# A change to a kernel

A Trainium2 kernel in raw Bass. Each change is traced through the code before it is run; then its result is given, and at the end why.

## The inputs

From the reference program:

~~~python
D_MODEL = 1024
BATCH = 1
SEQ = 512
DEPTH = 1
GRID_W = 64
CTX_LEN = 256
D_MIX = D_MODEL
D_REC = D_MIX // 2
D_ATT = D_MIX - D_REC
HEAD_DIM = 64
N_ATT_HEADS = D_ATT // HEAD_DIM
N_REC_BLOCKS = 8
REC_BLOCK = D_REC // N_REC_BLOCKS
CONV_W = 4
CONV_PAD_LEFT = 2
LRU_C = 8.0
WIN_ROWS = 8
WIN_COLS = 16
D_FF = 2816
N_MOD = 9
RES_W_FFN = 0.5
EPS = 1e-6
NEG_INF = -1e30
C_RG = D_REC
C_Q = 2 * D_REC
C_K = C_Q + D_ATT
C_V = C_K + D_ATT
D_IN = C_V + D_ATT
kernel_name = "hybrid_rglru_natten_macaron_dit_layer"
_drawn_inputs = setup_inputs
def setup_inputs(seed: int = 0) -> dict:
    key = jax.random.key(seed)
    ks = jax.random.split(key, 24)
    nrm = jax.random.normal
    f32 = jnp.float32
    lam_u = jax.random.uniform(ks[20], (DEPTH, 2, D_REC), f32, 0.9, 0.999)
    a0 = lam_u ** (1.0 / LRU_C)
    return {
        "x": nrm(ks[0], (BATCH, SEQ, D_MODEL), f32),
        "c": nrm(ks[1], (BATCH, D_MODEL), f32),
        "ctx": nrm(ks[2], (BATCH, CTX_LEN, D_MODEL), f32),
        "c_ctx": nrm(ks[3], (D_MODEL,), f32),
        "w_mod": nrm(ks[4], (DEPTH, D_MODEL, N_MOD * D_MODEL), f32) * D_MODEL ** -0.5,
        "b_mod": nrm(ks[5], (DEPTH, N_MOD * D_MODEL), f32) * 0.02,
        "norm_pre": 1.0 + 0.05 * nrm(ks[6], (DEPTH, 3, D_MODEL), f32),
        "norm_post": 1.0 + 0.05 * nrm(ks[7], (DEPTH, 3, D_MODEL), f32),
        "ffn1_w_gu": nrm(ks[8], (DEPTH, D_MODEL, 2 * D_FF), f32) * D_MODEL ** -0.5,
        "ffn1_w_down": nrm(ks[9], (DEPTH, D_FF, D_MODEL), f32) * D_FF ** -0.5,
        "ffn2_w_gu": nrm(ks[10], (DEPTH, D_MODEL, 2 * D_FF), f32) * D_MODEL ** -0.5,
        "ffn2_w_down": nrm(ks[11], (DEPTH, D_FF, D_MODEL), f32) * D_FF ** -0.5,
        "w_in": nrm(ks[12], (DEPTH, D_MODEL, D_IN), f32) * D_MODEL ** -0.5,
        "w_out": nrm(ks[13], (DEPTH, D_MIX, D_MODEL), f32) * D_MIX ** -0.5,
        "conv_w": nrm(ks[14], (DEPTH, CONV_W, D_REC), f32) * CONV_W ** -0.5,
        "conv_b": nrm(ks[15], (DEPTH, D_REC), f32) * 0.02,
        "lru_wa": nrm(ks[16], (DEPTH, 2, N_REC_BLOCKS, REC_BLOCK, REC_BLOCK), f32) * REC_BLOCK ** -0.5,
        "lru_ba": nrm(ks[17], (DEPTH, 2, D_REC), f32) * 0.02,
        "lru_wx": nrm(ks[18], (DEPTH, 2, N_REC_BLOCKS, REC_BLOCK, REC_BLOCK), f32) * REC_BLOCK ** -0.5,
        "lru_bx": nrm(ks[19], (DEPTH, 2, D_REC), f32) * 0.02,
        "lru_lambda": jnp.log(a0) - jnp.log1p(-a0),
        "na_rpb": nrm(ks[21], (DEPTH, N_ATT_HEADS, 2 * WIN_ROWS - 1, 2 * WIN_COLS - 1), f32) * 0.1,
    }
def setup_inputs(seed=0):
    import zlib
    import numpy as np
    out = dict(_drawn_inputs(seed))
    spreads = {}
    factors = {'conv_b': 3.67, 'lru_ba': 49.223, 'lru_bx': 8.0, 'na_rpb': 50.909}
    for name, (base, spread) in spreads.items():
        noise = np.random.default_rng([zlib.crc32(name.encode()), seed]).standard_normal(out[name].shape)
        drawn = base * np.exp(spread * noise) if base else spread * noise
        out[name] = __import__('jax').numpy.asarray(drawn.astype(out[name].dtype))
    for name, factor in factors.items():
        out[name] = (out[name] * factor).astype(out[name].dtype)
    return out
~~~

## The kernel

This version passes the check below. Parts that the changes do not touch are left out, as marked.

~~~python
from contextlib import ExitStack
import concourse.bass as bass
from concourse import mybir
F32 = mybir.dt.float32
F32R = mybir.dt.float32r
ALU = mybir.AluOpType
ACT = mybir.ActivationFunctionType
AX_X = mybir.AxisListType.X
P = 128
D = 1024
KC = D // P
HALF_D = D // 2
LAT, CTX = 512, 256
TOK = LAT + CTX
NLT, NCT = LAT // P, CTX // P
NTT = NLT + NCT
FF = 2816
FC = FF // P
PAIRS = FC // 2 - 1
REC = 512
RC = REC // P
GRID_W, ROWS = 64, 8
NH, DH = 8, 64
HPAIRS = NH // 2
QCOLS = 16
KCOLS = 32
# ... lines 27 to 29 left out
UNITS = 2 * NBLK
# ... lines 31 to 46 left out
N_ALT, N_IN, N_OUT = 16, 20, 8
T_GATE = 2 * N_ALT
T_OUT = T_GATE + (N_IN - N_ALT)
# ... lines 50 to 65 left out
def mix_use(n):
    return MIX[n % SLOTS], U_MIX[MIX[n % SLOTS]] + n // SLOTS
# ... lines 68 to 71 left out
def build(nc, x, c, ctx_in, c_ctx, w_mod, b_mod, norm_pre, norm_post, w_gu1, w_dn1, w_gu2, w_dn2,
# ... lines 73 to 82 left out
    with ExitStack() as ctx:
        base = 16512
        ctx.enter_context(nc.sbuf_tensor("fence", [P, (229344 - base) // 4], F32))
        def at(name, off, shape, dt=F32):
            return nc.alloc_sbuf_tensor_at(name, shape, dt, offset=base + off)
        YX_O = 0
        HH_O = YX_O + 4 * NTT * D
        HL_O = HH_O + 4 * KC * TOK
        W_O = HL_O + 4 * KC * TOK
        M_O = W_O + 3 * SLOTS * 4 * D
        S_O = M_O + 62656
        YX = at("YX", YX_O, [P, NTT, D])
        HH = at("HH", HH_O, [P, KC, TOK], F32R)
        HL = at("HL", HL_O, [P, KC, TOK], F32R)
        WR = at("WR", W_O, [P, SLOTS, D])
        WH = at("WH", W_O + SLOTS * 4 * D, [P, SLOTS, D], F32R)
        WL = at("WL", W_O + 2 * SLOTS * 4 * D, [P, SLOTS, D], F32R)
        R1 = at("R1", M_O, [P, P])
        R2 = at("R2", M_O + 512, [P, P])
        ZERO = at("ZERO", M_O + 1024, [P, 256])
        LT = at("LT", M_O + 2048, [P, 6, 8])
# ... lines 104 to 109 stand in the diff
        MACC = at("MACC", M_O + 26624, [P, 2, 512])
        MH = at("MH", M_O + 30720, [P, 2, 512], F32R)
        ML = at("ML", M_O + 34816, [P, 2, 512], F32R)
        DIAG = at("DIAG", M_O + 18432, [P, 2, KC, P])
        XST = at("XST", M_O + 30720, [P, 2, D])
        GROW = at("GROW", M_O + 38912, [P, 2, D])
        YG = at("YG", M_O + 47104, [P, 2, D])
        DG = at("DG", M_O + 55296, [P, NTT, P])
        ONES = at("ONES", M_O + 59392, [P, P])
        Y2 = at("Y2", M_O + 18432, [P, NLT, D])
        DIAG2 = at("DIAG2", M_O + 55296, [P, 1, KC, P])
        XR = at("XR", M_O, [P, RC, PADW])
        T = at("T", M_O + 12416, [P, 3, SCANW])
        Q = at("Q", M_O + 21696, [P, HPAIRS, LAT])
        K = at("K", M_O + 29888, [P, HPAIRS, TOK])
# ... lines 125 to 139 left out
        BIAS3 = HHf[:, :, LAT:TOK]
        BIAS0 = HLf[:, :, LAT:TOK]
        BIASM = HLf[:, 2:6, 0:LAT]
        YR6 = at("YR6", M_O + 42176, [P, 6, LAT], F32R)
        YR7 = [at(f"YR7_{j}", HL_O + 4 * TOK * (6 + j), [P, LAT], F32R) for j in range(2)]
        YRH = [YR6[:, j, :] for j in range(4)]
# ... lines 146 to 151 stand in the diff
        PTH = at("PTH", M_O + 16512, [P, 2, LOCK + CTX], F32R)
        PTL = at("PTL", W_O + 3 * 4 * D, [P, 2, LOCK + CTX], F32R)
        JUNK5 = at("JUNK5", M_O + 16512, [P, D])
        ONES5 = at("ONES5", M_O + 20608, [P, P])
        MASK = at("MASK", M_O + 21120, [P, 3, KCOLS])
        qk_at = [W_O + 4 * 4 * D, W_O]
        QH = [at(f"QH{e}", qk_at[e], [P, LAT], F32R) for e in range(2)]
        QL = [at(f"QL{e}", qk_at[e] + 2048, [P, LAT], F32R) for e in range(2)]
        KH = [at(f"KH{e}", qk_at[e] + 4096, [P, TOK], F32R) for e in range(2)]
# ... lines 161 to 167 stand in the diff
            n = 4
            for v in shape[1:]:
# ... lines 170 to 173 left out
        IDENT = small("IDENT", [P, P])
# ... lines 175 to 184 left out
        RS = small("RS", [P, 32])
# ... lines 186 to 188 left out
        DEN = small("DEN", [P, UNITS])
        RDEN = small("RDEN", [P, UNITS])
        PS = ctx.enter_context(nc.psum_tensor("PS", [P, 8, 512], F32))
        def sem(name):
            return ctx.enter_context(nc.semaphore(name))
        landed, hi_made, lo_made, used = ([sem(f"{n}{i}") for i in range(SLOTS)]
                                          for n in ("landed", "hi_made", "lo_made", "used"))
        x_in = [sem(f"x_in{i}") for i in range(NTT)]
        xst_in = [sem(f"xst_in{i}") for i in range(2)]
        mod_in = [sem(f"mod_in{i}") for i in range(2)]
        c_in, rows_in, rpb_zeroed, rpb_put, rpb_spread, bias_in, gw_in, stored = (sem(n) for n in (
            "c_in", "rows_in", "rpb_zeroed", "rpb_put", "rpb_spread", "bias_in", "gw_in", "stored"))
        zero_set, ident_set, mhalf_set, y_zeroed, gw_zeroed, pads_zeroed, ones_set = (sem(n) for n in (
            "zero_set", "ident_set", "mhalf_set", "y_zeroed", "gw_zeroed", "pads_zeroed", "ones_set"))
        c_turned, rows_turned, c1_made, c2_made, cs_made, c4_hi, c4_made, lam_abs, lam_exp, logc_made = (sem(n) for n in (
            "c_turned", "rows_turned", "c1_made", "c2_made", "cs_made", "c4_hi", "c4_made", "lam_abs", "lam_exp", "logc_made"))
        mrow_act, mrow_dve, mod01_turned, mod01_made, a_made, mod_own, mod_hi, mod_lo, mod_red, mod_made, mod78_made = (
            sem(n) for n in ("mrow_act", "mrow_dve", "mod01_turned", "mod01_made", "a_made", "mod_own", "mod_hi",
                             "mod_lo", "mod_red", "mod_made", "mod78_made"))
        sq_pre, sq_post, rstd_pre, rstd_post, pool_own, dve_own = (sem(n) for n in (
            "sq_pre", "sq_post", "rstd_pre", "rstd_post", "pool_own", "dve_own"))
        dg_made, turned, h_hi, h_32, h_lo, h_lo_c = (sem(n) for n in (
            "dg_made", "turned", "h_hi", "h_32", "h_lo", "h_lo_c"))
        silu_made, au_made, a_hi, a_lo = ([sem(f"{n}{r}") for r in range(2)] for n in (
            "silu_made", "au_made", "a_hi", "a_lo"))
        y_ready, y_added, diag_made, grow_ps, grow_made, ysum, yg_pool, yg_dve, resid, onesr_set = (sem(n) for n in (
            "y_ready", "y_added", "diag_made", "grow_ps", "grow_made", "ysum", "yg_pool", "yg_dve", "resid",
# ... lines 216 to 234 stand in the diff
            ntok = TOK if n == 0 else LAT
            return ntok, 2 * ntok // P, n * (FC // 2), n * (PAIRS + 1) * 2 * NTT
        def added_before(n):
            return n * PAIRS * 2 * NTT
# ... lines 239 to 243 left out
        def _(sp):
# ... lines 245 to 266 left out
            def ffn_loads(n, w_gu, w_dn, uses, B, A, Dn):
# ... lines 268 to 287 left out
                def pair(i, last, spread=False):
                    if not last:
                        up(B, i + 2, i * 2 + 4)
                    elif n == 0:
                        mix_load(0)
                        mix_load(1)
                    down(i + 1, i * 2 + 2)
                    if not last:
                        up(A, i + 2, i * 2 + 5)
                    elif n == 0:
                        mix_load(2)
                        mix_load(3)
                    if n == 0:
                        for q in (2, 3):
                            sp.wait_ge(mod_own, i * 16 + 4 * q - 4)
                            mod_load(i, q)
                        if not last:
                            for q in (0, 1):
                                sp.wait_ge(mod_own, i * 16 + 4 * q + 12)
                                mod_load(i + 1, q)
                    if spread:
                        spread_bias(i)
# ... lines 310 to 363 left out
        def _(act):
# ... lines 365 to 370 left out
            def square(src, junk, col, done):
# ... lines 372 to 374 left out
                nc.scalar.activation(junk, src, ACT.Square, scale=D ** -0.5, accum_out=SS[:, col:col + 1]).then_inc(done, 1)
            def h_full(n):
                for k in range(KC):
                    b = 2 * (k % 4)
# ... lines 379 to 388 stand in the diff
                    if PRE_T[n] == NTT:
                        ins = nc.scalar.activation(h32(n, k)[:, LAT:TOK], PS[:, b + 1, 0:CTX], ACT.Identity,
                                                   bias=MOD[:, m, 1:2], scale=APRE[:, k, 1:2])
                    ins.then_inc(h_32, 1)
            def ffn(n, uses, B, A, Dn):
                ntok, nj, cb, yb = ffn_counts(n)
                nh = len(token_halves(ntok))
                def silu(r, cnt, bank):
                    g = (A, B)[r][0]
                    act.wait_ge(used[g], cnt + uses[g] - cb)
# ... lines 399 to 402 left out
                def high(r, cnt):
                    act.wait_ge(au_made[r], cnt)
                    nc.scalar.activation(AH[:, r, 0:ntok], SG[:, r, 0:ntok], ACT.Copy).then_inc(a_hi[r], 1)
                def tiles(slots, use):
                    for s in slots:
                        make_hi(s, uses[s] + use)
                def pair(i, whole):
                    if n == 0:
                        act.wait_ge(mod_own, i * 16 + 16)
                        nc.scalar.activation(MH[:, :, :], MACC[:, :, :], ACT.Copy).then_inc(mod_hi, 1)
                    silu(1, i + cb + 2, 0)
                    if whole:
                        tiles(B, i + 2)
                    act.wait_ge(y_ready, i * nj + yb + nj)
                    high(1, i + cb + 2)
                    tiles(Dn, i + 1)
                    silu(0, i + cb + 2, 4)
                    if whole:
                        tiles(A, i + 2)
                    high(0, i + cb + 2)
# ... lines 423 to 433 left out
            def grow_out(n, dsts):
                act.wait_ge(grow_ps, n + 1)
                for dst, bank in dsts:
                    ins = nc.scalar.activation(dst.rearrange("p (a n) -> p a n", a=2), PS[:, bank:bank + 2, :], ACT.Copy)
                ins.then_inc(grow_made, 1)
# ... lines 439 to 500 left out
            def rec_unit(r):
# ... lines 502 to 507 left out
                nc.scalar.activation(T[:, 1, :].rearrange("p (h w) -> p h w", h=2), PS[:, 6:8, 0:HSW],
                                     ACT.Sigmoid, bias=C2[:, R_BX + j:R_BX + j + 1]).then_inc(x_sig, 1)
                act.wait_ge(r_sig, r + 1)
# ... lines 511 to 516 left out
            for n in range(N_IN):
# ... lines 518 to 522 left out
                if n >= N_ALT:
                    if n == N_ALT:
                        act.wait_ge(scanned, 2 * RC)
# ... lines 526 to 528 left out
            for j in range(10):
                act.wait_ge(vt, j + 1)
                nc.scalar.activation(v_hi(j, slice(0, LAT)), PS[:, j % 4, :], ACT.Copy).then_inc(vt_hi, 1)
# ... lines 532 to 539 stand in the diff
                    act.wait_ge(maxed, ub + u + 1)
                    if u >= 2:
                        act.wait_ge(pt_ps, ub + u - 1)
                    nc.scalar.activation(PR[:, u % 2, :], PS[:, u % 2, :], ACT.Exp, bias=NMX[:, u % UNITS:u % UNITS + 1],
                                         accum_out=DEN[:, u % UNITS:u % UNITS + 1]).then_inc(exps, 1)
                def transposed_hi(u):
                    act.wait_ge(pt_ps, ub + u + 1)
                    if u >= 2:
                        act.wait_ge(pv, ub + u - 1)
# ... lines 549 to 554 stand in the diff
                exponentials(1)
                for u in range(2 * UNITS):
# ... lines 557 to 562 left out
            act.wait_ge(pv, HPAIRS * UNITS)
# ... lines 564 to 573 left out
        def _(pool):
# ... lines 575 to 579 left out
            def make_lo(s, u):
                pool.wait_ge(hi_made[s], u - RAW[s] + 1)
                nc.gpsimd.tensor_tensor(WL[:, s, :], WR[:, s, :], WH[:, s, :].bitcast(F32),
                                        ALU.subtract).then_inc(lo_made[s], 1)
            def rstd(col, t, ready, cnt, done):
# ... lines 585 to 590 stand in the diff
                    nc.gpsimd.tensor_tensor(HL[:, k, LAT:TOK], h32(n, k)[:, LAT:TOK], HH[:, k, LAT:TOK].bitcast(F32),
                                            ALU.subtract).then_inc(h_lo_c, 1)
            def ffn(n, uses, B, A, Dn):
                def tiles(slots, use):
# ... lines 595 to 599 left out
                with pool.Fori(0, PAIRS if n == 0 else PAIRS - 1, 1) as i:
                    tiles(B, i + 2)
                    tiles(Dn, i + 1)
                    tiles(A, i + 2)
                if n == 1:
                    tiles(Dn, PAIRS)
            def post(n):
                for t in range(POST_T[n] + 1):
                    if n != 1 and t < POST_T[n] and t % 2 == 0:
                        pool.wait_ge(ysum, t + 1 + (NTT if n == 2 else 0))
                        if t == 0:
                            pool.wait_ge(grow_made, n + 1)
                        else:
                            pool.wait_ge(resid, POST_N[n] + t - 1)
                        nc.gpsimd.tensor_tensor(YG[:, 0, :], y_acc(n // 2, t), GROW[:, 0 if t < NLT else 1, :],
                                                ALU.mult).then_inc(yg_pool, 1)
# ... lines 616 to 622 stand in the diff
                                    pattern=[[-1, P]], channel_multiplier=1).then_inc(ident_set, 1)
# ... lines 624 to 631 stand in the diff
                make_lo(s, U_FFN1[s])
            pool.wait_ge(turned, KC)
# ... lines 634 to 641 left out
            pool.wait_ge(h_lo, 2 * KC)
            pool.wait_ge(h_lo_c, 2 * KC)
# ... lines 644 to 649 left out
            pool.wait_ge(scanned, 2 * RC)
            nc.gpsimd.memset(ONES5[:, :], 1.0).then_inc(ones_set, 1)
# ... lines 652 to 658 left out
            window(1, 0, 32, 7, 8, -1)
# ... lines 660 to 671 stand in the diff
                if p >= 2:
                    pool.wait_ge(scores, UNITS * (p - 1))
                else:
                    for s in ((4, 5), (0, 1))[e]:
                        pool.wait_ge(lo_made[s], mix_use((35, T_OUT + 3)[e])[1] - RAW[s] + 1)
                nc.gpsimd.tensor_copy(QH[e][:, :], Q[:, p, :])
                nc.gpsimd.tensor_copy(KH[e][:, :], K[:, p, :]).then_inc(qk_hi, 1)
                pool.wait_ge(qk_hi, p + 1)
                nc.gpsimd.tensor_tensor(QL[e][:, :], Q[:, p, :], QH[e][:, :].bitcast(F32), ALU.subtract)
# ... lines 681 to 692 stand in the diff
            post(1)
            for s in B2 + A2:
                make_lo(s, U_FFN2[s])
            pool.wait_ge(turned, 3 * KC)
            nc.gpsimd.memset(Y2[:, :, :], 0.0).then_inc(y_zeroed, 1)
            nc.gpsimd.memset(ONES[:, :], 1.0).then_inc(ones_set, 1)
# ... lines 699 to 701 left out
        def _(pe):
            def turn(n, chunks):
                last = PRE_T[n] - 1
                def part(k, tiles):
                    for t in tiles:
                        bank, col = (2 * (k % 4), t) if t < NLT else (2 * (k % 4) + 1, t - NLT)
                        pe.wait_ge(dg_made, PRE_N[n] + t + 1)
# ... lines 709 to 712 left out
                for k in early:
                    if n == 1 and k == 2:
                        pe.wait_ge(ysum, NTT)
# ... lines 716 to 741 left out
            def ffn(n, uses, B, A, Dn):
                ntok, nj, cb, yb = ffn_counts(n)
# ... lines 744 to 775 left out
                with pe.Fori(0, PAIRS, 1) as i:
                    pe.wait_ge(au_made[1], i + cb + 1)
# ... lines 778 to 780 left out
                    for r in range(2):
                        pe.wait_ge(a_lo[r], i + cb + 1)
                    def reduce_mod():
                        pe.wait_ge(mod_lo, i + 1)
                        for m in range(4):
                            for r in range(2):
                                c0 = 4 * m + 2 * r
# ... lines 788 to 792 left out
                    for j in range(nj):
                        if n == 0 and j == 3:
                            pe.wait_ge(mod_made, i + 1)
# ... lines 796 to 798 left out
                        if n == 0 and j == 0:
# ... lines 800 to 805 stand in the diff
                    pe.wait_ge(a_lo[r], cb + PAIRS + 1)
                for j in range(nj):
# ... lines 808 to 815 stand in the diff
                pe.wait_ge(diag_made, n + 1)
                for g in range(streams):
                    for k in range(KC):
                        b = bank + 2 * g + k // 4
                        ins = nc.tensor.matmul(PS[:, b, (k % 4) * P:(k % 4) * P + P], ones[:, :],
                                               diag[:, g, k, :], start=True, stop=True)
                ins.then_inc(grow_ps, 1)
# ... lines 823 to 828 left out
            pe.wait_ge(ident_set, 1)
            pe.wait_ge(c_in, 32)
            nc.tensor.transpose(PS[:, 3, 0:2 * KC], R1[0:2 * KC, :], IDENT[0:2 * KC, 0:2 * KC]).then_inc(c_turned, 1)
# ... lines 832 to 859 left out
            for n in range(N_IN):
# ... lines 861 to 880 left out
                if n in REC_STEP:
# ... lines 882 to 886 left out
                    else:
                        pe.wait_ge(x_sig, r)
# ... lines 889 to 897 left out
            for j in range(10):
                if j >= 4:
                    pe.wait_ge(vt_lo, j - 3)
                for t in range(HPAIRS):
                    if j < 8:
                        k0 = ROWS * KSTART[j // 2] + P * (j % 2)
                        src = V[:, t, k0:k0 + P]
                    else:
# ... lines 906 to 913 stand in the diff
                ub = i * (2 * UNITS)
                def score(u):
# ... lines 916 to 922 left out
                    for dst, keys in ((0, slice(ROWS * KSTART[b], ROWS * KSTART[b] + LOCK)), (LOCK, slice(LAT, TOK))):
                        n = keys.stop - keys.start
                        ins = three(PS[:, u % 2, dst:dst + n], QH[e][ph, q], QL[e][ph, q], KH[e][ph, keys],
                                    KL[e][ph, keys], True, True)
# ... lines 927 to 934 stand in the diff
                    for j in range(4):
# ... lines 936 to 939 left out
                                    v_hi(r, bass.ds(off, DH)), v_lo(r, off, DH), j == 0, j == 3)
# ... lines 941 to 946 stand in the diff
                        ins = nc.tensor.transpose(PS[:, 6 + e, b * P:b * P + P], ON[:, b, :], IDENT[:, :])
# ... lines 948 to 964 left out
            pe.wait_ge(yr_lo, RC)
# ... lines 966 to 987 left out
            pe.wait_ge(wo_done, NLT)
            for k in range(4):
                pe.nop().then_inc(used[mix_use(T_OUT + 4 + k)[0]], 1)
# ... lines 991 to 993 left out
        def _(dve):
# ... lines 995 to 999 left out
            def a_columns(n):
                g = C1[:, R_PRE + KC * n:R_PRE + KC * n + KC].unsqueeze(2).broadcast_to([P, KC, 2])
                nc.vector.scalar_tensor_tensor(out=APRE[:, :, :], in0=MOD[:, 24 * n + 8:24 * n + 16, :], scalar=1.0,
                                               in1=g, op0=ALU.add, op1=ALU.mult).then_inc(a_made, 1)
            def diagonal(n, streams, diag, res_w):
                g = C2[:, R_POST + KC * n:R_POST + KC * n + KC].unsqueeze(2).broadcast_to([P, KC, 2])
                after_own(nc.vector.scalar_tensor_tensor(out=GCOL[:, :, :], in0=MOD[:, 24 * n + 16:24 * n + 24, :],
                                                         scalar=res_w, in1=g, op0=ALU.mult, op1=ALU.mult))
                for r in range(streams):
                    for k in range(KC):
                        ins = nc.vector.tensor_scalar(diag[:, r, k, :], IDENT[:, :], GCOL[:, k, r:r + 1], None, ALU.mult)
# ... lines 1011 to 1022 stand in the diff
                def times_u(r, cnt, bank):
                    dve.wait_ge(silu_made[r], cnt)
                    g = (A, B)[r][1]
                    dve.wait_ge(used[g], cnt + uses[g] - cb)
                    s = SG[:, r, 0:ntok].rearrange("p (h w) -> p h w", h=nh)
                    nc.vector.tensor_tensor(s, s, PS[:, bank:bank + nh, 0:ntok // nh], ALU.mult).then_inc(au_made[r], 1)
                    dve.wait_ge(a_hi[r], cnt)
                    nc.vector.tensor_tensor(AL[:, r, 0:ntok], SG[:, r, 0:ntok], AH[:, r, 0:ntok].bitcast(F32),
                                            ALU.subtract).then_inc(a_lo[r], 1)
# ... lines 1032 to 1038 stand in the diff
                                dve.wait_ge(mod_in[(k // 2) % 2], i * 32 + 16 * (k // 4) + 16)
                            for r in range(2):
# ... lines 1041 to 1050 left out
                        nc.vector.tensor_tensor(ML[:, :, :], MACC[:, :, :], MH[:, :, :].bitcast(F32),
                                                ALU.subtract).then_inc(mod_lo, 1)
# ... lines 1053 to 1055 left out
                        nc.vector.tensor_tensor(MOD[:, bass.ds(i * 4 + 16, 4), :],
                                                PS[:, 7, 0:16].rearrange("p (m r a) -> p m r a", r=2, a=2)[:, :, :, 0], bm,
                                                ALU.add).then_inc(mod_made, 1)
                    for j in range(nj):
                        dve.wait_ge(y_ready, i * nj + yb + j + 1)
# ... lines 1061 to 1067 stand in the diff
                def rest(q):
                    dve.wait_ge(rstd_post, POST_N[n] + q + 1)
                    c0 = POST_C[n] + q
# ... lines 1071 to 1080 left out
                    if n == 0:
                        dve.wait_ge(xst_in[q % 2], 16 * (q // 2 + 1))
# ... lines 1083 to 1105 stand in the diff
                    b = 4 + 2 * (t % 2)
                    y = y_acc(n // 2, t)
                    y2 = y.rearrange("p (a n) -> p a n", a=2)
                    nc.vector.tensor_tensor(y2, y2, PS[:, b:b + 2, :], ALU.add).then_inc(ysum, 1)
                    if t % 2 == 1:
                        if t >= 3:
                            dve.wait_ge(resid, POST_N[n] + t - 1)
                        else:
# ... lines 1114 to 1134 stand in the diff
            nc.vector.tensor_copy(C1[:, :], PS[:, 2, 0:N_R1]).then_inc(c1_made, 1)
# ... lines 1136 to 1138 left out
            nc.vector.tensor_tensor(MOD[:, 0:2 * KC, :], PS[:, 4, 0:4 * KC].rearrange("p (m a) -> p m a", a=2),
                                    C1[:, R_BMOD:R_BMOD + 2 * KC].unsqueeze(2).broadcast_to([P, 2 * KC, 2]),
                                    ALU.add).then_inc(mod01_made, 1)
# ... lines 1142 to 1150 left out
            nc.vector.tensor_tensor(C4[:, :, 1:4:2], CS[:, :, :],
                                    C4[:, :, 0:4:2].bitcast(F32), ALU.subtract).then_inc(c4_made, 1)
# ... lines 1153 to 1158 left out
            for d in (17, 15, 13, 11, 9, 7, 5, 3):
                after_own(nc.vector.scalar_tensor_tensor(out=acc, in0=acc, scalar=1.0 / d, in1=s2, op0=ALU.add, op1=ALU.mult))
            after_own(nc.vector.scalar_tensor_tensor(out=acc, in0=acc, scalar=1.0, in1=s1, op0=ALU.add, op1=ALU.mult))
            after_own(nc.vector.tensor_scalar(mn, lam, 0.0, LRU_C, ALU.min, ALU.mult))
# ... lines 1163 to 1170 stand in the diff
            h_high(1)
            M8 = MOD[:, 56:72, :]
            def project_out(n):
                s, u = mix_use(step_tile(n))
# ... lines 1175 to 1216 left out
            def rec_unit(r):
# ... lines 1218 to 1232 left out
                last = CTX0 + (CTX - 1 if d == 0 else 0)
# ... lines 1234 to 1238 left out
                else:
# ... lines 1240 to 1242 left out
                    nc.vector.tensor_tensor(y, y, hs[:, 0:LAT], ALU.add).then_inc(scanned, 1)
# ... lines 1244 to 1254 left out
            dve.wait_ge(h_32, 2 * KC)
            a_columns(2)
            dve.wait_ge(scanned, 2 * RC)
            for j in range(RC):
                y = XR[:, j, 2:2 + LAT]
                dve.wait_ge(gelu_out, j + 1)
                nc.vector.tensor_tensor(y, y, GR[:, j, :], ALU.mult).then_inc(yr_f, 1)
            for j in range(10):
                if j == 8:
                    s, u = mix_use(T_OUT)
                    dve.wait_ge(lo_made[s], u - RAW[s] + 1)
# ... lines 1266 to 1278 stand in the diff
                ub = i * (2 * UNITS)
                def row_max(u):
# ... lines 1281 to 1287 left out
                    nc.vector.tensor_tensor(s, s, bias.rearrange("p (r x) -> p x r", r=ROWS), ALU.add).then_inc(biased, 1)
                    dve.wait_ge(biased, ub + u + 1)
                    c0 = u % UNITS
                    nc.vector.tensor_reduce(NMX[:, c0:c0 + 1], PS[:, u % 2, :], AX_X, ALU.max, negate=True).then_inc(maxed, 1)
                def transposed_lo(u):
                    dve.wait_ge(pt_hi, ub + u + 1)
                    nc.vector.tensor_tensor(PTL[:, u % 2, :], PS[:, 2 + u % 2, :], PTH[:, u % 2, :].bitcast(F32),
                                            ALU.subtract).then_inc(pt_lo, 1)
                def normed(u):
                    e, b, h = u // UNITS, u % UNITS // 2, u % 2
                    c0 = u % UNITS
# ... lines 1299 to 1301 left out
                    nc.vector.reciprocal(RDEN[:, c0:c0 + 1], DEN[:, c0:c0 + 1]).then_inc(inverted, 1)
                    dve.wait_ge(inverted, ub + u + 1)
                    nc.vector.tensor_scalar(ON[:, b, DH * h:DH * h + DH], PS[:, 4 + h, DH * b:DH * b + DH],
# ... lines 1305 to 1310 stand in the diff
                                            ALU.subtract).then_inc(ya_lo, 1)
# ... lines 1312 to 1321 left out
                normed(2 * UNITS - 1)
# ... lines 1323 to 1330 stand in the diff
        "na_rpb"]
# ... lines 1332 to 1346 left out
~~~

## The check

Each version is built for the chip and then run in the instruction-level simulator with its race detector on. The run must end, and the outputs must be finite and agree with the reference within bounds. A version can fail by a data race, a semaphore race, a deadlock, NaN or inf, wrong values, a read of memory that it has not written, or a refusal by the build. The simulator fills memory that was never written with NaN and refuses most reads of bytes that still belong to an earlier tile.

## Change 1, to the kernel above

~~~diff
--- before.py
+++ after.py
@@ -104,6 +104,7 @@
         AH = at("AH", M_O, [P, 2, TOK], F32R)
         AL = at("AL", M_O + 6144, [P, 2, TOK], F32R)
         SG = at("SG", M_O + 12288, [P, 2, TOK])
+        H32 = at("H32", M_O + 6144, [P, 4, TOK])
         JUNK = at("JUNK", M_O + 12288, [P, D])
         MROW = at("MROW", M_O + 47104, [P, 2 * D])
         MRAW = at("MRAW", M_O + 18432, [P, 2, 2, 512])
@@ -146,6 +147,7 @@
         YRL = [YR6[:, 4, :], YR6[:, 5, :], YR7[0][:, :], YR7[1][:, :]]
         YAH = at("YAH", M_O, [P, HPAIRS, LAT], F32R)
         YAL = at("YAL", M_O + 54464, [P, HPAIRS, LAT], F32R)
+        GROW5T = at("GROW5T", M_O + 54464 + 4096, [P, D])
         GROW5 = at("GROW5", M_O + 8192, [P, D])
         DIAG5 = at("DIAG5", M_O + 12416, [P, 1, KC, P])
         PR = at("PR", M_O + 12416, [P, 2, LOCK + CTX])
@@ -161,7 +163,7 @@
         KL = [at(f"KL{e}", YX_O + 4 * NLT * D + 3072 * e, [P, TOK], F32R) for e in range(2)]
         ON = at("ON", YX_O + 4 * NLT * D + 6144, [P, NBLK, P])
         DG5 = at("DG5", M_O + 34816, [P, NLT, P])
-        H5 = at("H5", M_O + 38080, [P, 2, LAT])
+        H5 = at("H5", M_O + 38080, [P, 4, LAT])
         so = [S_O]
         def small(name, shape, dt=F32):
             t = at(name, so[0], shape, dt)
@@ -216,19 +218,19 @@
             "onesr_set"))
         proj_out, gelu_out, xc_made, gates, r_sig, x_sig, r_at, om_made, root, scanned = (sem(n) for n in (
             "proj_out", "gelu_out", "xc_made", "gates", "r_sig", "x_sig", "r_at", "om_made", "root", "scanned"))
-        vt, vt_hi, vt_lo, biasm_in, bias_made, biasm_made, mask_set, yr_f, yr_hi, yr_lo = (sem(n) for n in (
-            "vt", "vt_hi", "vt_lo", "biasm_in", "bias_made", "biasm_made", "mask_set", "yr_f", "yr_hi", "yr_lo"))
+        vt, vt_hi, vt_lo, biasm_in, bias_made, yr_f, yr_hi, yr_lo = (sem(n) for n in (
+            "vt", "vt_hi", "vt_lo", "biasm_in", "bias_made", "yr_f", "yr_hi", "yr_lo"))
         qk_hi, qk_made, scores, biased, maxed, exps, pt_ps, pt_hi, pt_lo, pv, inverted, on_made, ot, ya_hi, ya_lo = (
             sem(n) for n in ("qk_hi", "qk_made", "scores", "biased", "maxed", "exps", "pt_ps", "pt_hi", "pt_lo", "pv",
                              "inverted", "on_made", "ot", "ya_hi", "ya_lo"))
-        wo_done = sem("wo_done")
+        wo_done, grow5_made = sem("wo_done"), sem("grow5_made")
         PRE_T, POST_T = [NTT, NTT, NLT], [NTT, NLT, NLT]
         PRE_C, POST_C = [0, 12, 22], [6, 18, 26]
         PRE_N, POST_N = [0, NTT, 2 * NTT], [0, NTT, NTT + NLT]
         def dg(n):
             return DG5 if n == 2 else DG
         def h32(n, k):
-            return SG[:, k % 2, :] if n < 2 else H5[:, k % 2, :]
+            return H32[:, k % 4, :] if n < 2 else H5[:, k % 4, :]
         def y_acc(n, t):
             return YX[:, t, :] if n == 0 else Y2[:, t, :]
         def ffn_counts(n):
@@ -379,10 +381,10 @@
                     if k == 0:
                         act.wait_ge(a_made, n + 1)
                     act.wait_ge(turned, n * KC + k + 1)
-                    if k >= 2:
-                        act.wait_ge(h_lo, n * KC + k - 1)
+                    if k >= 4:
+                        act.wait_ge(h_lo, n * KC + k - 3)
                         if PRE_T[n] == NTT:
-                            act.wait_ge(h_lo_c, n * KC + k - 1)
+                            act.wait_ge(h_lo_c, n * KC + k - 3)
                     m = 24 * n + k
                     ins = nc.scalar.activation(h32(n, k)[:, 0:LAT], PS[:, b, 0:LAT], ACT.Identity,
                                                bias=MOD[:, m, 0:1], scale=APRE[:, k, 0:1])
@@ -532,8 +534,7 @@
             for j in range(RC):
                 act.wait_ge(yr_f, j + 1)
                 nc.scalar.activation(YRH[j], XR[:, j, 2:2 + LAT], ACT.Copy).then_inc(yr_hi, 1)
-            act.wait_ge(yr_lo, RC)
-            grow_out(1, [(GROW5[:, :], 4)])
+            grow_out(1, [(GROW5T[:, :], 6)])
             with act.Fori(0, HPAIRS // 2, 1) as i:
                 ub = i * (2 * UNITS)
                 def exponentials(u):
@@ -549,6 +550,7 @@
                     nc.scalar.activation(PTH[:, u % 2, :], PS[:, 2 + u % 2, :], ACT.Copy).then_inc(pt_hi, 1)
                 def output_hi(e):
                     act.wait_ge(ot, i * 2 + e + 1)
+                    act.wait_ge(yr_lo, RC)
                     nc.scalar.activation(YAH[:, bass.ds(i * 2 + e, 1), :].rearrange("p a (r c) -> p (a c) r", r=ROWS),
                                          PS[:, 6 + e, :].rearrange("p (c r) -> p c r", r=ROWS), ACT.Copy).then_inc(ya_hi, 1)
                 exponentials(0)
@@ -585,6 +587,11 @@
                 pool.wait_ge(ready, cnt)
                 after_own(nc.gpsimd.tensor_scalar(MS[:, t:t + 1], SS[:, col:col + 1], EPS, None, ALU.add))
                 nc.gpsimd.tensor_tensor(RS[:, col:col + 1], MS[:, t:t + 1], MHALF[:, :], ALU.pow).then_inc(done, 1)
+            def diagonal_pre(n, t):
+                rstd(PRE_C[n] + t, t, sq_pre, PRE_N[n] + t + 1, rstd_pre)
+                pool.wait_ge(rstd_pre, PRE_N[n] + t + 1)
+                r = RS[:, PRE_C[n] + t:PRE_C[n] + t + 1].broadcast_to([P, P])
+                nc.gpsimd.tensor_tensor(dg(n)[:, t, :], IDENT[:, :], r, ALU.mult).then_inc(dg_made, 1)
             def h_low(n):
                 for k in range(KC):
                     pool.wait_ge(h_hi, n * KC + k + 1)
@@ -616,7 +623,7 @@
                     if t < POST_T[n]:
                         rstd(POST_C[n] + t, t, sq_post, POST_N[n] + t + 1, rstd_post)
                     if n < 2 and t >= 1:
-                        rstd(PRE_C[n + 1] + t - 1, t - 1, sq_pre, PRE_N[n + 1] + t, rstd_pre)
+                        diagonal_pre(n + 1, t - 1)
             nc.gpsimd.memset(ZERO[:, :], 0.0).then_inc(zero_set, 1)
             after_own(nc.gpsimd.memset(IDENT[:, :], 0.0))
             nc.gpsimd.affine_select(out=IDENT[:, :], in_=IDENT[:, :], compare_op=ALU.not_equal, fill=1.0, base=0,
@@ -624,8 +631,9 @@
             nc.gpsimd.memset(MHALF[:, :], -0.5).then_inc(mhalf_set, 1)
             nc.gpsimd.memset(ONES[:, :], 1.0).then_inc(ones_set, 1)
             pool.wait_ge(mhalf_set, 1)
+            pool.wait_ge(ident_set, 1)
             for t in range(NTT):
-                rstd(PRE_C[0] + t, t, sq_pre, t + 1, rstd_pre)
+                diagonal_pre(0, t)
             make_lo(B1[0], U_FFN1[B1[0]])
             h_low(0)
             for s in (B1[1],) + A1:
@@ -660,12 +668,13 @@
             window(1, 0, 32, 120, -8, 1)
             window(2, 0, 16, 7 - 64, 8, -1)
             window(2, 16, 16, 184 - 128, -8, 1)
-            nc.gpsimd.memset(DEN[:, :], 0.0).then_inc(mask_set, 1)
+            def mask_bias(v, b):
+                view = b.rearrange("p a (r x) -> p a r x", x=KCOLS)
+                m = MASK[:, v, :].unsqueeze(1).unsqueeze(1).broadcast_to([P, view.shape[1], view.shape[2], KCOLS])
+                nc.gpsimd.tensor_tensor(view, view, m, ALU.add).then_inc(bias_made, 1)
             pool.wait_ge(bias_in, 32)
-            for v, b in ((0, BIAS0), (2, BIAS3)):
-                view = b.rearrange("p a (r x) -> p a r x", x=KCOLS)
-                m = MASK[:, v, :].unsqueeze(1).unsqueeze(1).broadcast_to([P, NH, ROWS, KCOLS])
-                nc.gpsimd.tensor_tensor(view, view, m, ALU.add).then_inc(bias_made, 1)
+            mask_bias(0, BIAS0)
+            mask_bias(2, BIAS3)
             make_lo(*mix_use(35))
             def heads(p):
                 e = p % 2
@@ -681,12 +690,20 @@
                 nc.gpsimd.tensor_tensor(KL[e][:, :], K[:, p, :], KH[e][:, :].bitcast(F32), ALU.subtract).then_inc(qk_made, 1)
             pool.wait_ge(proj_out, N_ALT)
             heads(0)
-            for t in range(T_OUT, T_OUT + 4):
+            for t in range(T_OUT, T_OUT + 2):
                 make_lo(*mix_use(t))
+            pool.wait_ge(biasm_in, 16)
+            mask_bias(1, BIASM)
+            for t in range(T_OUT + 2, T_OUT + 4):
+                make_lo(*mix_use(t))
+            heads(1)
             for j in range(RC):
                 pool.wait_ge(yr_hi, j + 1)
                 nc.gpsimd.tensor_tensor(YRL[j], XR[:, j, 2:2 + LAT], YRH[j].bitcast(F32), ALU.subtract).then_inc(yr_lo, 1)
-            for p in range(1, HPAIRS):
+            pool.wait_ge(yr_lo, RC)
+            pool.wait_ge(grow_made, 2)
+            nc.gpsimd.tensor_copy(GROW5[:, :], GROW5T[:, :]).then_inc(grow5_made, 1)
+            for p in range(2, HPAIRS):
                 heads(p)
             for t in range(T_OUT + 4, N_MIX):
                 make_lo(*mix_use(t))
@@ -800,6 +817,8 @@
                             reduce_mod()
                     pe.wait_ge(y_added, i * nj + ab + nj - 2)
                     up(0, i + 1, 4)
+                pe.wait_ge(au_made[1], cb + PAIRS + 1)
+                grow(2 * n, 2 if n == 0 else 1, 0, ONES, DIAG if n == 0 else DIAG2, (1, 3)[n])
                 for q in range(2):
                     pe.wait_ge(lo_made[Dn[q]], uses[Dn[q]] - RAW[Dn[q]] + PAIRS + 1)
                 for r in range(2):
@@ -808,8 +827,6 @@
                     if j >= 4 and j % 2 == 0:
                         pe.wait_ge(ysum, n * NTT + j // 2 - 1)
                     down_unit(j, PAIRS, 4 + j % 4).then_inc(y_ready, 1)
-                    if j == 1:
-                        grow(2 * n, 2 if n == 0 else 1, 0, ONES, DIAG if n == 0 else DIAG2, (1, 3)[n])
                 release_down(yb + nj * (PAIRS + 1))
             def grow(n, streams, bank, ones, diag, ones_count):
                 pe.wait_ge(ones_set, ones_count)
@@ -906,8 +923,8 @@
                         src = V[:, t, LAT + (j - 8) * P:LAT + (j - 7) * P]
                     ins = nc.tensor.transpose(PS[:, j % 4, t * P:t * P + P], src, IDENT[:, :])
                 ins.then_inc(vt, 1)
-            pe.wait_ge(r_sig, 2 * RC)
-            grow(1, 1, 4, ONES5, DIAG5, 2)
+            pe.wait_ge(x_sig, 2 * RC)
+            grow(1, 1, 6, ONES5, DIAG5, 2)
             pe.wait_ge(x_sig, 2 * RC)
             pe.wait_ge(vt_lo, 10)
             with pe.Fori(0, HPAIRS // 2, 1) as i:
@@ -927,8 +944,6 @@
                     ins.then_inc(scores, 1)
                 def weighted_sum(u):
                     e, b, h = u // UNITS, u % UNITS // 2, u % 2
-                    if u == 0:
-                        pe.wait_ge(grow_made, 2)
                     pe.wait_ge(pt_lo, ub + u + 1)
                     if u >= 2:
                         pe.wait_ge(on_made, ub + u - 1)
@@ -941,6 +956,8 @@
                     ins.then_inc(pv, 1)
                 def turn_output(e):
                     pe.wait_ge(on_made, ub + UNITS * (e + 1))
+                    if e == 0:
+                        pe.wait_ge(grow_made, 2)
                     if e == 1:
                         pe.wait_ge(ya_lo, i * 2 + 1)
                     for b in range(NBLK):
@@ -1011,12 +1028,15 @@
                 ins.then_inc(diag_made, 1)
             def h_high(n):
                 w = TOK if PRE_T[n] == NTT else LAT
-                for k in range(KC):
-                    dve.wait_ge(h_32, n * KC + k + 1)
-                    nc.vector.tensor_copy(HH[:, k, 0:w], h32(n, k)[:, 0:w]).then_inc(h_hi, 1)
-                    dve.wait_ge(h_hi, n * KC + k + 1)
-                    nc.vector.tensor_tensor(HL[:, k, 0:LAT], h32(n, k)[:, 0:LAT], HH[:, k, 0:LAT].bitcast(F32),
-                                            ALU.subtract).then_inc(h_lo, 1)
+                for k in range(KC + 1):
+                    if k < KC:
+                        dve.wait_ge(h_32, n * KC + k + 1)
+                        nc.vector.tensor_copy(HH[:, k, 0:w], h32(n, k)[:, 0:w]).then_inc(h_hi, 1)
+                    if k:
+                        q = k - 1
+                        dve.wait_ge(h_hi, n * KC + q + 1)
+                        nc.vector.tensor_tensor(HL[:, q, 0:LAT], h32(n, q)[:, 0:LAT], HH[:, q, 0:LAT].bitcast(F32),
+                                                ALU.subtract).then_inc(h_lo, 1)
             def ffn(n, uses, B, A):
                 ntok, nj, cb, yb = ffn_counts(n)
                 nh = len(token_halves(ntok))
@@ -1032,7 +1052,7 @@
                 times_u(1, cb + 1, 2)
                 times_u(0, cb + 1, 6)
                 dve.wait_ge(y_zeroed, n + 1)
-                with dve.Fori(0, PAIRS, 1) as i:
+                def pair(i, last=False):
                     if n == 0:
                         for k in range(KC):
                             if k % 2 == 0:
@@ -1061,7 +1081,14 @@
                         y = y_acc(n, j // 2)[:, HALF_D * (j % 2):HALF_D * (j % 2) + HALF_D]
                         nc.vector.tensor_tensor(y, y, PS[:, 4 + j % 4, :], ALU.add).then_inc(y_added, 1)
                     times_u(1, i + cb + 2, 2)
+                    if last:
+                        dve.wait_ge(mod_made, PAIRS)
+                        diagonal(0, 2, DIAG, 0.5)
                     times_u(0, i + cb + 2, 6)
+                with dve.Fori(0, PAIRS - 1 if n == 0 else PAIRS, 1) as i:
+                    pair(i)
+                if n == 0:
+                    pair(PAIRS - 1, True)
             def post(n):
                 tiles = POST_T[n]
                 yb = {0: PAIRS * 2 * NTT, 2: (PAIRS + 1) * 2 * NTT + PAIRS * 2 * NLT}.get(n)
@@ -1083,23 +1110,16 @@
                         x0 = XST[:, q % 2, :]
                     nc.vector.scalar_tensor_tensor(out=YX[:, q, :], in0=yg, scalar=RS[:, c0:c0 + 1], in1=x0, op0=ALU.mult,
                                                    op1=ALU.add).then_inc(resid, 1)
-                def next_diagonal(q):
-                    dve.wait_ge(rstd_pre, PRE_N[n + 1] + q + 1)
-                    c0 = PRE_C[n + 1] + q
-                    nc.vector.tensor_scalar(dg(n + 1)[:, q, :], IDENT[:, :], RS[:, c0:c0 + 1], None,
-                                            ALU.mult).then_inc(dg_made, 1)
                 yg_b, yg_pb = (0, NTT // 2, NTT // 2 + NLT)[n], (0, 0, NTT // 2)[n]
                 for t in range(tiles):
                     if n == 1:
                         if t == 0:
-                            dve.wait_ge(grow_made, n + 1)
+                            dve.wait_ge(grow5_made, 1)
                         if t >= 2:
                             dve.wait_ge(resid, POST_N[n] + t - 1)
                         dve.wait_ge(sq_post, POST_N[n] + t + 1)
                         nc.vector.tensor_tensor(YX[:, NLT + t % 2, :], PS[:, 2 * t:2 * t + 2, :].rearrange("p a n -> p (a n)"),
                                                 GROW5[:, :], ALU.mult).then_inc(yg_dve, 1)
-                        if t >= 1:
-                            next_diagonal(t - 1)
                         rest(t)
                         continue
                     dve.wait_ge(y_ready, yb + 2 * t + 2)
@@ -1114,21 +1134,10 @@
                             dve.wait_ge(grow_made, n + 1)
                         dve.wait_ge(ysum, t + 1 + (NTT if n == 2 else 0))
                         nc.vector.tensor_tensor(YG[:, 1, :], y, GROW[:, 0 if t < NLT else 1, :], ALU.mult).then_inc(yg_dve, 1)
-                    if t >= 2 and n < 2:
-                        next_diagonal(t - 2)
                     if t >= 1:
                         rest(t - 1)
                 if n != 1:
-                    if n < 2:
-                        next_diagonal(tiles - 2)
                     rest(tiles - 1)
-                if n < 2:
-                    next_diagonal(tiles - 1)
-            dve.wait_ge(ident_set, 1)
-            for t in range(NTT):
-                dve.wait_ge(rstd_pre, t + 1)
-                nc.vector.tensor_scalar(DG[:, t, :], IDENT[:, :], RS[:, PRE_C[0] + t:PRE_C[0] + t + 1], None,
-                                        ALU.mult).then_inc(dg_made, 1)
             dve.wait_ge(used[M01[-1]], U_FFN1[M01[-1]])
             nc.vector.tensor_copy(MROW[0:2, D:2 * D].rearrange("p (a n) -> p a n", a=2), PS[0:2, 6:8, :]).then_inc(mrow_dve, 1)
             dve.wait_ge(rows_turned, 1)
@@ -1163,8 +1172,6 @@
             nc.vector.scalar_tensor_tensor(out=LOGC[:, :], in0=acc, scalar=-2.0 * LRU_C, in1=mn, op0=ALU.mult,
                                            op1=ALU.add).then_inc(logc_made, 1)
             ffn(0, U_FFN1, B1, A1)
-            dve.wait_ge(mod_made, PAIRS)
-            diagonal(0, 2, DIAG, 0.5)
             dve.wait_ge(h_32, KC)
             a_columns(1)
             post(0)
@@ -1266,13 +1273,7 @@
                 dve.wait_ge(vt_hi, j + 1)
                 nc.vector.tensor_tensor(v_lo(j, 0, LAT), PS[:, j % 4, :], v_hi(j, slice(0, LAT)).bitcast(F32),
                                         ALU.subtract).then_inc(vt_lo, 1)
-            dve.wait_ge(biasm_in, 16)
-            dve.wait_ge(mask_set, 1)
-            view = BIASM.rearrange("p a (r x) -> p a r x", x=KCOLS)
-            m = MASK[:, 1, :].unsqueeze(1).unsqueeze(1).broadcast_to([P, HPAIRS, 2 * ROWS, KCOLS])
-            nc.vector.tensor_tensor(view, view, m, ALU.add).then_inc(biasm_made, 1)
-            dve.wait_ge(biasm_made, 1)
-            dve.wait_ge(bias_made, 2)
+            dve.wait_ge(bias_made, 3)
             s, u = mix_use(T_OUT + 1)
             dve.wait_ge(lo_made[s], u - RAW[s] + 1)
             with dve.Fori(0, HPAIRS // 2, 1) as i:
@@ -1305,6 +1306,7 @@
                                             RDEN[:, c0:c0 + 1], None, ALU.mult).then_inc(on_made, 1)
                 def output_lo(e):
                     dve.wait_ge(ya_hi, i * 2 + e + 1)
+                    dve.wait_ge(grow5_made, 1)
                     ap = YAL[:, bass.ds(i * 2 + e, 1), :].rearrange("p a (r c) -> p (a c) r", r=ROWS)
                     hi = YAH[:, bass.ds(i * 2 + e, 1), :].rearrange("p a (r c) -> p (a c) r", r=ROWS).bitcast(F32)
                     nc.vector.tensor_tensor(ap, PS[:, 6 + e, :].rearrange("p (c r) -> p c r", r=ROWS), hi,
@@ -1323,8 +1325,8 @@
                 output_lo(1)
             post(1)
             h_high(2)
+            diagonal(2, 1, DIAG2, 0.5)
             ffn(1, U_FFN2, B2, A2)
-            diagonal(2, 1, DIAG2, 0.5)
             post(2)
 _INS = ["x", "c", "ctx", "c_ctx", "w_mod", "b_mod", "norm_pre", "norm_post", "ffn1_w_gu", "ffn1_w_down", "ffn2_w_gu",
         "ffn2_w_down", "w_in", "w_out", "conv_w", "conv_b", "lru_wa", "lru_ba", "lru_wx", "lru_bx", "lru_lambda",
~~~

### Trace

1. Hunks in order.
   - H32 is added at M_O+6144, four slots, for `h32` with n<2.
   - GROW5T is added at M_O+58560. H5 grows to four slots.
   - `mask_set` and `biasm_made` go, `grow5_made` comes.
   - `h_full` reuses a slot at k>=4.
   - Act drops its early `yr_lo` wait, writes GROW5T from bank 6, and waits `yr_lo` in `output_hi`.
   - Pool gains `diagonal_pre`, which builds DG/DG5. It also masks BIASM, runs `heads(1)` earlier and copies GROW5T to GROW5. The DEN memset goes.
   - PE runs the ffn `grow` before the last down units. `grow(1)` moves from banks 4,5 to 6,7, and the `grow_made` wait moves to `turn_output`.
   - DVE pipelines `h_high`, peels the last pair with `diagonal(0)` in it, drops `next_diagonal`, waits `bias_made` 3 and moves `diagonal(2)` before `ffn(1)`.

2. H32 spans 6144 to 6144+4*3072=18432, over AL (6144..12288), SG (12288..18432) and JUNK. DIAG and MRAW start at 18432, so there is no spill. Could ffn(0)'s last AL readers still run when `h_full(1)` writes? Act waits `turned` n*KC+k+1. Those transposes follow the down matmuls on PE, and the Trainium skill's TensorE page says matmuls complete in program order. The squares into JUNK precede `dg_made` through `sq_pre`, so they are also ordered before `turned`.

3. XR (0..12416) now overlaps H32 from 6144, where only its tail overlapped before. Pool waits `h_lo` 2*KC and `h_lo_c` 2*KC before the unprinted lines that presumably zero the pads. Projections into XR contract over all eight chunks of HH and HL, so the last DVE and Pool h32 reads come first as long as PE takes `h_lo` and `h_lo_c`; those waits are left out. The overlap existed before in SG against XR/T, and nothing printed breaks it.

4. Slot reuse: k=4 writes slot 0, last read for k=0. The wait is `h_lo >= n*KC+1`, exactly the increment for q=0, and likewise `h_lo_c`. At k=7 the count is n*KC+4, for chunk 3 in slot 3. In DVE's new loop, k=0 copies, k=1 copies and then subtracts q=0, and k=8 only subtracts q=7. Act's k=4 needs `h_lo` 1, which arrives at DVE k=1 after `h_32` 2. No cycle.

5. H5 spans 38080..46272, now over YR6 (42176 up) as well as K's tail, but below YG at 47104. YR6's last readers are the output-projection matmuls, earlier on PE than turn(2), and Act waits `turned` before writing. GROW (38912) is written again only after ffn(1). Closed.

6. `diagonal_pre`: rstd increments `rstd_pre`, Pool waits PRE_N+t+1, then multiplies IDENT by a broadcast RS column, all SBUF fp32, which GpSimd may do. `ident_set` is waited first. DG is rewritten for n=1 only after `sq_pre`, which follows `resid`, itself after ffn(0) and so after turn(0). In `post`, iteration t waits `sq_pre` for t-1, whose residual needs `rstd_post` t-1 and YG from earlier steps. The order is that of the former rstd call, so no new cycle. DVE lost its own `ident_set` wait, but `rows_turned` comes from PE transposes behind PE's `ident_set` wait, before any `diagonal`.

7. `diagonal(0)` in the peeled pair: PAIRS=11-1=10, so the loop covers 0..8 and the call is i=9. DIAG 18432..26624 is exactly MRAW. Could a `mod_load` still land? SP loads nothing for i+1 when last, and DVE's pair consumes q=0..3 of i=9 before the modulation reaches `mod_made` 10. Its inputs MOD 16..23 come from i=0,1. Closed.

8. ffn `grow` banks: for n=0 two streams fill banks 0..3, for n=1 banks 0,1. PE waits `au_made[1] >= cb+11`, the increment of `times_u(1, 9+cb+2, 2)`, which follows `silu(1)` on bank 0. `diagonal` follows that `times_u` on DVE and needs no further PE work, so `diag_made` arrives. Later down units use 4+j%4. The next writer of banks 0..3 is turn, behind `dg_made`, `resid` and `grow_made`.

9. `grow(1)` in banks 6,7: the last rec reader is Act's sigmoid of `PS[:, 6:8]`, giving `x_sig`, and PE waits 2*RC=8. Banks 4,5 lost `r_sig` on PE; does `weighted_sum` race with the r sigmoid? Act waits `r_sig` itself in each unit, and `weighted_sum` follows `pt_lo`, after `pt_hi`, issued by Act past that wait. `turn_output(0)` waits `grow_made` 2 before overwriting bank 6, and e=1 (bank 7) comes later. Closed.

10. GROW5T: 58560+4096=62656, the end of the M area. It covers YAL chunks 2,3, and every `output_lo` waits `grow5_made`. Act writes it after all four `yr_f`, so the GR product has been read. If GR lies there, as its printed neighbours suggest, that closes it. ONES (59392) was last read by `grow(0)` and is refilled after `turned` 24. Pool copies to GROW5 (8192..12288, over XR) after `yr_lo` 4, itself past `yr_hi` 4, so every XR read is done. YAH is 0..8192 and does not touch it; `output_hi` waits `yr_lo` 4.

11. PR over DIAG5 (12416): Act's exponentials follow `grow_ps` 2 in its own order. `post(1)` waits `grow5_made` before reading GROW5. Closed.

12. BIASM masking: four chunks of 512 give [P,4,16,32], matching MASK's broadcast. DVE waits `bias_made` 3. MASK is made on Pool, and the old code read rows 0 and 2 there with no `mask_set` wait; `window`'s own ordering is left out. DEN is never read before `accum_out` writes it, and the second trip reused its columns unzeroed, so the memset supplied nothing.

13. Pool order: could `biasm_in` stall behind something Pool has not made? SP's lines are left out. `make_lo` for T_OUT and T_OUT+1, which DVE needs, precede the wait. `heads(1)` waits `lo_made` of slots 0 and 1, already issued on Pool. `heads(2)` waits `scores` for unit 0, fed by `heads(0)` and `bias_made` 3. No printed cycle.

14. `diagonal(2)` earlier: DIAG2 55296..59392 overlays YAL and GROW5T. `h_high(2)` has followed turn(2), past the output projection, and ONES begins at 59392. `diag_made` 3 is waited by grow(2).

15. The riskiest new access is the GROW5 route over XR and YAL, closed by `pool.wait_ge(yr_lo, RC)` with `grow5_made`. Remaining doubt sits in SP's unseen BIASM load order and the projection waits. The forecast is that the version passes.

Verdict before the run: it passes the check (chance of passing: 81 in 100).

### Result

The version passed the check.

## Why change 1 passed

A near version was refused by the build:

~~~text
ValueError: I-1733 (InstTensorCopy): ins[0], tensor 'PS', is in PSUM, which the Pool engine (nc.gpsimd) cannot read or write, and the compiler refuses it. Issue this instruction on nc.vector or nc.scalar, or give it a tensor in SBUF
  line 1343, in kernel: build(nc, *args)
  line 573, in build: @block.gpsimd
  line 703, in _: nc.gpsimd.tensor_copy(GROW5[:, :].rearrange("p (a n) -> p a n", a=2), PS[:, 6:8, :]).then_inc(grow5_made, 1)
~~~

From that version to this one (the hunks that bear on the fault; 4 others are left out):

~~~diff
--- before.py
+++ after.py
@@ -148,4 +148,5 @@
         YAH = at("YAH", M_O, [P, HPAIRS, LAT], F32R)
         YAL = at("YAL", M_O + 54464, [P, HPAIRS, LAT], F32R)
+        GROW5T = at("GROW5T", M_O + 54464 + 4096, [P, D])
         GROW5 = at("GROW5", M_O + 8192, [P, D])
         DIAG5 = at("DIAG5", M_O + 12416, [P, 1, KC, P])
@@ -534,4 +535,5 @@
                 act.wait_ge(yr_f, j + 1)
                 nc.scalar.activation(YRH[j], XR[:, j, 2:2 + LAT], ACT.Copy).then_inc(yr_hi, 1)
+            grow_out(1, [(GROW5T[:, :], 6)])
             with act.Fori(0, HPAIRS // 2, 1) as i:
                 ub = i * (2 * UNITS)
@@ -700,6 +702,6 @@
                 nc.gpsimd.tensor_tensor(YRL[j], XR[:, j, 2:2 + LAT], YRH[j].bitcast(F32), ALU.subtract).then_inc(yr_lo, 1)
             pool.wait_ge(yr_lo, RC)
-            pool.wait_ge(grow_ps, 2)
-            nc.gpsimd.tensor_copy(GROW5[:, :].rearrange("p (a n) -> p a n", a=2), PS[:, 6:8, :]).then_inc(grow5_made, 1)
+            pool.wait_ge(grow_made, 2)
+            nc.gpsimd.tensor_copy(GROW5[:, :], GROW5T[:, :]).then_inc(grow5_made, 1)
             for p in range(2, HPAIRS):
                 heads(p)
@@ -956,5 +958,5 @@
                     pe.wait_ge(on_made, ub + UNITS * (e + 1))
                     if e == 0:
-                        pe.wait_ge(grow5_made, 1)
+                        pe.wait_ge(grow_made, 2)
                     if e == 1:
                         pe.wait_ge(ya_lo, i * 2 + 1)
@@ -1305,4 +1307,5 @@
                 def output_lo(e):
                     dve.wait_ge(ya_hi, i * 2 + e + 1)
+                    dve.wait_ge(grow5_made, 1)
                     ap = YAL[:, bass.ds(i * 2 + e, 1), :].rearrange("p a (r c) -> p (a c) r", r=ROWS)
                     hi = YAH[:, bass.ds(i * 2 + e, 1), :].rearrange("p a (r c) -> p (a c) r", r=ROWS).bitcast(F32)
~~~

The easiest place to break is moving the gate row from PSUM banks 6 and 7 into `GROW5`, which lies over `XR` and so must wait until `XR` has been read. Pool makes that last read, the `YRL` subtraction, so Pool writes `GROW5`.

The near version's Pool instruction read `PS[:, 6:8, :]` directly. The message names that instruction and operand: PSUM cannot be read or written by Pool. The Trainium skill's PSUM page gives the same rule.

Here `grow_out(1, [(GROW5T[:, :], 6)])` makes ScalarE, which may read PSUM, copy the banks to SBUF. Pool then waits `pool.wait_ge(grow_made, 2)` and runs `nc.gpsimd.tensor_copy(GROW5[:, :], GROW5T[:, :])`, SBUF to SBUF.

The added buffer holds from code lines. `GROW5T` covers 58560 to 62656, which is chunks 2 and 3 of `YAL`, and `dve.wait_ge(grow5_made, 1)` in `output_lo` keeps `YAL` from overwriting it before the copy. `pe.wait_ge(grow_made, 2)` in `turn_output` keeps bank 6 until ScalarE has read it; bank 7 follows in PE order. `pool.wait_ge(yr_lo, RC)` guards `XR`. `grow_out(1, ...)` also raises `grow_made`, which `n + 1` in `post` counts. Removing one of these waits is not run.

On a chip. No chip run of this version is shown, and a pass in the simulator leaves that open.

The trace in hindsight. The forecast was right. Steps 9 and 10 decided it by closing the banks, the `GROW5T` bytes and the `GROW5` copy. They never asked whether Pool may read the copy's source, the point on which the near version was refused.

Step 8's "`diagonal` follows that `times_u` on DVE" holds only for n=0; `diagonal(2, 1, DIAG2, 0.5)` precedes `ffn(1)`. Step 13's "waits `scores` for unit 0" is wrong: at p=2 the wait is `UNITS * (p - 1)`, that is UNITS, all units of pair 0. Neither changes the outcome.

Step 3's projection waits, step 5's "only after ffn(1)", step 10's place of `GR` and step 13's SP order rest on left-out lines. The pass settles these for the simulator's run only.

To carry over. When a copy out of PSUM moves to Pool, check that its source is first brought to SBUF by ScalarE or VectorE, then check who else owns the staging bytes and which wait holds them off.
